# A change to a kernel

A Trainium2 kernel in Tile. Each change is traced through the code before it is run; then its result is given, and at the end why.

## The inputs

From the reference program:

~~~python
D_MODEL = 1024
BATCH = 1
SEQ = 1024
DEPTH = 1
MIX_WIDTH = D_MODEL
DA_WIDTH = MIX_WIDTH // 2
ML_WIDTH = MIX_WIDTH - DA_WIDTH
DA_HEADS = 4
DA_VDIM = DA_WIDTH // DA_HEADS
DA_QKDIM = DA_VDIM // 2
DA_QK_COLS = DA_HEADS * 2 * DA_QKDIM
ML_HEADS = 4
ML_DIM = ML_WIDTH // ML_HEADS
ML_CHUNK = 64
ML_CONV = 4
FFN_CONV = 3
D_FF = 2816
Q_BLOCK = 128
NORM_EPS = 1e-6
IN_SIZES = (DA_QK_COLS, DA_QK_COLS, DA_WIDTH, 2 * ML_WIDTH, ML_WIDTH, ML_WIDTH, ML_HEADS, ML_HEADS)
IN_COLS = DA_QK_COLS * 2 + DA_WIDTH + 4 * ML_WIDTH + 2 * ML_HEADS
kernel_name = "hybrid_diffattn_mlstm_convglu"
_first_inputs = setup_inputs
_narrow_inputs = setup_inputs
~~~

The reference program's inputs, by name, type and shape:

~~~text
x: float32 [1, 1024, 1024]
attn_norm_w: float32 [1, 1024]
w_in: float32 [1, 1024, 3592]
mlstm_conv_w: float32 [1, 4, 1024]
mlstm_conv_b: float32 [1, 1024]
mlstm_igate_b: float32 [1, 4]
mlstm_fgate_b: float32 [1, 4]
lambda_q1: float32 [1, 64]
lambda_k1: float32 [1, 64]
lambda_q2: float32 [1, 64]
lambda_k2: float32 [1, 64]
diff_norm_w: float32 [1, 128]
mlstm_norm_w: float32 [1, 512]
w_out: float32 [1, 1024, 1024]
ffn_norm_w: float32 [1, 1024]
w_up: float32 [1, 1024, 5632]
ffn_conv_w: float32 [1, 3, 5632]
ffn_conv_b: float32 [1, 5632]
w_down: float32 [1, 2816, 1024]
final_norm_w: float32 [1024]
~~~

## The kernel

This version passes the check below. Parts that the changes do not touch are left out, as marked.

~~~python
import math
from contextlib import ExitStack
import numpy as np
import concourse.bass as bass
import concourse.tile as tile
from concourse import bass_utils, mybir
from concourse._compat import with_exitstack
F32 = mybir.dt.float32
F32R = mybir.dt.float32r
I32 = mybir.dt.int32
AF = mybir.ActivationFunctionType
ALU = mybir.AluOpType
PSUM = bass.MemoryType.PSUM
P = 128
S = 1024
D = 1024
NT = S // P
KC = D // P
H = 4
DFF = 2816
NJ = DFF // P
EPS = 1e-6
LAM_INIT = 0.8 - 0.6 * math.exp(-0.3 * 0)
CK = 128 ** -0.5
BIG = 1.0e34
SLOPE = [2.0 ** (-8.0 * (h + 1) / H) for h in range(H)]
LEAD = 5
DLEAD = 4
LAST = ([0, 1, 2], [3])
HELD = 4
YB = 3
RSC = -2.0 ** -13
@with_exitstack
def tile_hybrid(ctx: ExitStack, tc: tile.TileContext, I: dict, out: bass.AP):
    nc = tc.nc
    V = nc.vector
    A = nc.scalar
    PE = nc.tensor
    GP = nc.gpsimd
    cp = ctx.enter_context(tc.tile_pool(name="cp", bufs=1))
    sp = ctx.enter_context(tc.tile_pool(name="sp", bufs=2))
    dp = ctx.enter_context(tc.tile_pool(name="dp", bufs=1, space=bass.MemoryType.DRAM))
    class Scope:
        def __init__(self, name, **kw):
            self.st = ExitStack()
            self.pool = self.st.enter_context(tc.tile_pool(name=name, bufs=1, reuse_waits="tile", **kw))
        def t(self, shape, dt=F32, tag=None, bufs=1):
            return self.pool.tile(shape, dt, name=tag, tag=tag, bufs=bufs)
        def close(self):
            self.st.close()
    wp = Scope("wp")
    def sm8(n=8, name="s8"):
        return sp.tile([P, n], F32, name=name, tag=name)
    def rsqrt(v, n, k=""):
        y = sm8(n, "rs_a" + k)
        V.tensor_scalar(y.bitcast(I32), v.bitcast(I32), -0.5, 1597463007.0, op0=ALU.mult, op1=ALU.add)
        for i in range(3):
            u = sm8(n, "rs_u" + k)
            V.tensor_tensor(u, y, y, op=ALU.mult)
            V.scalar_tensor_tensor(u, u, -0.5, v, op0=ALU.mult, op1=ALU.mult)
            y2 = sm8(n, f"rs_{i}" + k)
            V.scalar_tensor_tensor(y2, u, 1.5, y, op0=ALU.add, op1=ALU.mult)
            y = y2
        return y
    def meps(ss, n, width, k=""):
        v = sm8(n, "mv" + k)
        V.tensor_scalar(v, ss, 1.0 / width, EPS, op0=ALU.mult, op1=ALU.add)
        return v
    cst = cp.tile([P, 4, P], F32, name="cst")
    ident, tri, mask, sel = (cst[:, i, :] for i in range(4))
    par = cp.tile([P, 56], F32, name="par")
# ... lines 72 to 74 left out
    gb = cp.tile([P, 8], F32, name="gb")
    lm = cp.tile([64, 4], F32, name="lm")
    ones = cp.tile([P, P], F32, name="ones")
    GP.memset(ones, 1.0)
    fcw = cp.tile([P, 2 * NJ, 4], F32, name="fcw")
    first = cp.tile([P, 1], F32, name="first")
    A.activation(first, ones[:, 0:1], AF.Tanh)
    V.tensor_scalar(wos[:, 0:4], wos[:, 0:4], 1.0 - LAM_INIT, None, op0=ALU.mult)
    mixed = dp.tile([NT, P, D], F32, name="mixed")
    x2d = dp.tile([NT, P, D], F32, name="x2d")
    actd = dp.tile([NJ, P, S], F32, name="actd")
    def split(dst, src, loeng, scale=None):
        if scale is None:
            A.activation(dst[:, 0, :], src, AF.Copy)
            loeng.tensor_tensor(dst[:, 1, :], src, dst[:, 0, :].bitcast(F32), op=ALU.subtract)
        else:
            A.activation(dst[:, 0, :], src, AF.Copy, scale=scale)
            V.scalar_tensor_tensor(dst[:, 1, :], src, scale, dst[:, 0, :].bitcast(F32), op0=ALU.mult, op1=ALU.subtract)
    def wtile():
        return wp.t([P, 2, 512], F32R, "w", 8)
    HV = (slice(0, 512), slice(512, 1024))
    def wpiece(src, scale, loeng, alloc=wtile):
        f = wp.t([P, 1024], F32, "wf", 2)
        nc.sync.dma_start(f, src)
        hl = []
        for t in HV:
            dst = alloc()
            hl.append(dst)
            split(dst, f[:, t], loeng, scale)
        return hl
# ... lines 105 to 111 left out
    def getw(ahead):
        n = used[0]
        used[0] += 1
        while len(made) < min(n + 1 + ahead, len(specs)):
            made.append(wpiece(*specs[len(made)]))
        return made[n]
    def ahead(n):
        while len(made) < min(used[0] + n, len(specs)):
            made.append(wpiece(*specs[len(made)]))
    def mm3(ps, sh, sl, mh, ml, first, last):
        PE.matmul(ps, sh, mh, start=first, stop=False)
        PE.matmul(ps, sh, ml, start=False, stop=False)
        PE.matmul(ps, sl, mh, start=False, stop=last)
    def mm3b(ps, sh, sl, w, first, last):
        PE.matmul(ps, sh, w[:, 0, :], start=first, stop=False)
        PE.matmul(ps, sl, w[:, 0, :], start=False, stop=False)
        PE.matmul(ps, sh, w[:, 1, :], start=False, stop=last)
    px = Scope("px")
    pr0 = Scope("pr0", side="right")
    pq = Scope("pq", side="right")
    pa = Scope("pa", side="right")
    psA = Scope("psA", space=PSUM)
    flip = [0]
    def small(shape):
        flip[0] ^= 1
        return psA.t(shape, tag="sa" if flip[0] else "sb")
    def big(shape):
        return psA.t(shape, tag="big", bufs=2)
    def mmps():
        return psA.t([P, 512], tag="mm", bufs=2)
    def rotate(n):
        return (mmps, lambda: big([P, 512]), lambda: small([P, 512]))[n % 3]()
    def banks(n):
        if n % 2 == 0:
            b = [big([P, S]) for _ in range(2)]
            return [b[k // 2][:, HV[k % 2]] for k in range(4)]
        return [mmps(), mmps(), small([P, 512]), small([P, 512])]
    XS = [P, 2, 512]
    WHERE = {"B11": (0, 0), "B12": (0, 1), "B21": (1, 0), "B22": (1, 1)}
    xb, raw = {}, {}
    def xbt():
        return px.t(XS, F32R, "xb", 16)
    def load_raw(n, i, tile_, cuts=False):
        a, hf = WHERE[n]
        k = 4 * a + 2 * i
        for c in ([slice(0, 1), slice(1, 2)] if cuts else [slice(0, 2)]):
            nc.sync.dma_start(tile_[:, c, :], I["xT"][:, k + c.start:k + c.stop, HV[hf]])
            if cuts and c.start == 0:
                first_weights()
    def split_x(n, i, f):
        hi, lo = xbt(), xbt()
        for c in range(2):
            k = 4 * WHERE[n][0] + 2 * i + c
            A.activation(hi[:, c, :], f[:, c, :], AF.Copy, scale=anw[:, k:k + 1])
            V.scalar_tensor_tensor(lo[:, c, :], f[:, c, :], anw[:, k:k + 1], hi[:, c, :].bitcast(F32), op0=ALU.mult, op1=ALU.subtract)
        xb.setdefault(n, []).append((hi, lo))
    def block(n, kc):
        return tuple(t[:, kc % 2, :] for t in xb[n][kc // 2])
    def xpart(kc, hf):
        return block(("B11", "B21", "B12", "B22")[kc // 4 + 2 * hf], kc % 4)
    ssx = cp.tile([P, NT], F32, name="ssx")
    wgf = pa.t([P, 512], tag="s", bufs=1)
    wg = wgf[:, 0:KC * 8].rearrange("p (c g) -> p c g", g=8)
    def square(tt):
        f = pa.t([P, S], tag="gs") if tt in (1, 3) else pr0.t([P, S], tag="B0")
        nc.sync.dma_start(f, I["x"][tt])
        A.activation(f, f, AF.Square, accum_out=ssx[:, tt:tt + 1])
    def scale_raw(n):
        for i in range(2):
            for c in range(2):
                k = 4 * WHERE[n][0] + 2 * i + c
                x_ = raw[n][i][:, c, :]
                V.tensor_scalar(x_, x_, anw[:, k:k + 1], None, op0=ALU.mult)
    wl, wt_, wn = [], {}, [0]
    WAHEAD = 6
    def wload(*srcs, spare=False):
        f = pa.t([P, 1024], tag="ta", bufs=4) if spare else wp.t([P, 1024], F32, "wf", 2)
        for s_, t in zip(srcs, HV if len(srcs) == 2 else (slice(0, 1024),)):
            nc.sync.dma_start(f[:, t], s_)
        return f
    def wprep(n):
        while wn[0] < min(n, len(wl)):
            wl[wn[0]](wn[0])
            wn[0] += 1
    def wtake(k, ahead=WAHEAD):
        wprep(k + 1 + ahead)
        return wt_.pop(k)
    def put(k, src, loeng):
        wt_[k] = wtile()
        split(wt_[k], src, loeng)
    shared = {}
    def half_pair(k, j, hf):
        if k == 0:
            nc.sync.dma_start(shared["f"][:, HV[1]], I["w_st"][2][:, HV[0]])
        elif k == 8:
            shared["f"] = shared["f8"]
        elif j % 2 == 0:
            shared["f"] = wload(*(I["w_st"][2 * jj][:, HV[hf]] for jj in (j, j + 1)))
        f = shared["f"][:, HV[j % 2]]
        if k < 2:
            wt_[k] = wtile()
# ... lines 213 to 216 left out
    def first_weights():
        f = shared["f"] = wp.t([P, 1024], F32, "wf", 2)
        nc.sync.dma_start(f[:, HV[0]], I["w_st"][0][:, HV[0]])
    def o_piece(k, i):
        if i % 2 == 0:
            shared["f"] = wload(I["w_mv"][2, i // 2])
        put(k, shared["f"][:, HV[i % 2]], V)
    for hf in range(2):
        wl += [lambda k, j=j, hf=hf: half_pair(k, j, hf) for j in range(4)]
        wl += [lambda k, i=i: o_piece(k, i) for i in range(4 * hf, 4 * hf + 4)]
    PORD = {0: (7, 4, 5, 6, 3)}
    GT, UP = {}, {}
    def pair_piece(k, j, p):
        h0, h1 = HV
# ... lines 231 to 247 left out
    OORD = (7, 4, 5, 6, 3)
    held = {}
    def hold(i):
        d = held[i] = pr0.t([P, 1024], tag="B0") if i else pa.t([P, 1024], tag="ta", bufs=4)
        nc.sync.dma_start(d, I["w_mv"][0, i])
        return d
# ... lines 254 to 274 left out
    def sum_raw(d, x_, y):
        for i in range(2):
            (V if i else GP).tensor_tensor(raw[d][i], raw[x_][i], raw[y][i], op=ALU.subtract)
    def split_sum(n, src, alloc=xbt, loeng=V):
        for f in raw[src]:
            hi, lo = alloc(), alloc()
            A.activation(hi, f, AF.Copy)
            loeng.tensor_tensor(lo, f, hi.bitcast(F32), op=ALU.subtract)
            xb.setdefault(n, []).append((hi, lo))
    RAWT = {"B11": (pq, "mqk", 8), "B12": (pq, "mqk", 8), "B21": (pa, "ta", 4), "B22": (pa, "ta", 4)}
    def get_raw(n, i):
        sc, tag, b = RAWT[n]
        f = sc.t(XS, tag=tag, bufs=b)
        raw.setdefault(n, []).append(f)
        load_raw(n, i, f, (n, i) == ("B11", 0))
        return f
    for i in range(2):
        f = get_raw("B11", i)
        if i == 0:
            wprep(1)
        split_x("B11", i, f)
        wprep(2 + 2 * i)
    scale_raw("B11")
    nc.sync.dma_start(cst, I["cst"])
    nc.sync.dma_start(wg, I["wg"])
    wprep(6)
    for n in ("B21", "B12", "B22"):
        if n == "B22":
            shared["f8"] = wload(*(I["w_st"][2 * jj][:, HV[1]] for jj in (0, 1)))
        for i in range(2):
            f = get_raw(n, i)
        scale_raw(n)
        if n != "B12":
            split_sum(n, n)
        if n == "B12":
            sum_raw("B11", "B12", "B11")
        wprep(8)
    sum_raw("B12", "B22", "B12")
    sum_raw("B22", "B22", "B11")
    sum_raw("B21", "B21", "B22")
    square(0)
    UP[0] = px.t(XS, tag="xb", bufs=16).rearrange("p c t -> p (c t)")
    nc.sync.dma_start(UP[0], I["w_st"][1])
    for tt in range(1, NT):
        square(tt)
    nc.sync.dma_start(gb, I["gb"].partition_broadcast(P))
    nc.sync.dma_start(lm, I["lm"])
    nc.sync.dma_start(fcw, I["fcw"])
    wg16 = pa.t([P, KC, 16], F32R, "wg16")
    V.tensor_copy(wg16[:, :, 0:8], wg)
    V.tensor_tensor(wg16[:, :, 8:16], wg, wg16[:, :, 0:8].bitcast(F32), op=ALU.subtract)
    rstd = cp.tile([P, NT], F32, name="rstd")
    rstdc = cp.tile([P, NT], F32, name="rstdc")
    rstdh = cp.tile([P, NT], F32, name="rstdh")
    RB = pr0.t([P, S], tag="RB")
    def stats():
        r = rsqrt(meps(ssx, NT, D), NT)
        V.tensor_copy(rstd, r)
        V.tensor_scalar(rstdc, r, CK, None, op0=ALU.mult)
        V.tensor_scalar(rstdh, r, 0.5, None, op0=ALU.mult)
        for hf in range(2):
            rbp = small([P, 512])
            for i in range(4):
                tt = hf * 4 + i
                PE.transpose(rbp[:, i * P:(i + 1) * P], rstd[:, tt:tt + 1].broadcast_to([P, P]), ident)
            A.activation(RB[:, hf * 512:(hf + 1) * 512], rbp, AF.Copy)
    def st_mm(ps, w, kc, hf):
        wt = w[kc // 4]
        k = slice(kc % 4 * P, (kc % 4 + 1) * P)
        mm3(ps, wt[:, 0, k], wt[:, 1, k], *xpart(kc, hf), kc == 0, kc == KC - 1)
    PROD = {1: "B11", 2: "B21", 3: "B22", 4: "T4", 5: "T1", 6: "T2", 7: "T3"}
    G = [pq.t([P, S], tag="mqk", bufs=8) for _ in range(4)]
    U = {}
    Tt = [pq.t([P, 2, 512], tag="Tt", bufs=4) for _ in range(4)]
    gs = pa.t([16, S], tag="gs")
    nprod = [0]
    def add(dst, src, ps):
        V.tensor_tensor(dst, src, ps, op=ALU.add)
    def qk_mm(ps, w, p, kc):
        k = slice(kc * P, (kc + 1) * P)
        mm3(ps, w[:, 0, k], w[:, 1, k], *block(PROD[p], kc), kc == 0, kc == 3)
    def tok(tiles, tt):
        return tiles[tt // 2][:, tt % 2, :]
    def od_mm(p, k, n):
        pss = banks(n)
        for kc in range(4):
            w = wtake(k + kc)
            sh, sl = block(PROD[p], kc)
            for tt in range(4):
                t = slice(tt * P, (tt + 1) * P)
                mm3b(pss[tt], sh[:, t], sl[:, t], w, kc == 0, kc == 3)
        return pss
    def gates_mm(*blocks):
        gp = small([16, 512])
        for n, (b, c0) in enumerate(blocks):
            for kc in range(4):
                for m, x_ in enumerate(block(b, kc)):
                    PE.matmul(gp, wg16[:, c0 + kc, :], x_, start=(n, kc, m) == (0, 0, 0), stop=(n, kc, m) == (len(blocks) - 1, 3, 1))
        return gp
    k = 0
    for p in (1, 2):
        for j in (0, 2):
            pss = [rotate(p + j // 2 + 1 if p == 1 else 4 - j // 2) for _ in range(2)]
            ws = [wtake(k + i, 4 if k == 0 else WAHEAD) for i in range(2)]
            for kc in range(4):
                for ps, w in zip(pss, ws):
                    qk_mm(ps, w, p, kc)
            for i in range(2):
                g0, g1 = (G[j + i][:, t] for t in HV)
                if p == 1:
                    A.activation(g1, pss[i], AF.Copy)
                else:
                    add(g0, g1, pss[i])
            k += 2
        pss = od_mm(p, k, p)
        k += 4
        for tt in range(4):
            if p == 1:
                A.activation(tok(Tt, 4 + tt), pss[tt], AF.Copy)
            else:
                add(tok(Tt, tt), tok(Tt, 4 + tt), pss[tt])
        if p == 1:
            split_sum("T4", "B21", loeng=GP)
            split_sum("T3", "B12", lambda: pr0.t(XS, F32R, "vda", 4))
        gp = gates_mm(("B11", 0) if p == 1 else ("B21", 4))
        if p == 1:
            V.tensor_copy(gs[:, HV[0]], gp)
            V.tensor_copy(gs[:, HV[1]], gp)
            split_sum("T1", "B11")
        else:
            add(gs[:, HV[0]], gs[:, HV[0]], gp)
            split_sum("T2", "B22")
    def conv_qk(ct, u):
        V.tensor_tensor(u, u, RB, op=ALU.mult)
        acc = pa.t([P, S], tag="ta", bufs=4)
        A.activation(acc, u, AF.Identity, bias=mcb[:, ct:ct + 1], scale=mcw[:, ct, 3:4])
        for d in (1, 2, 3):
            V.scalar_tensor_tensor(acc[:, d:], u[:, :S - d], mcw[:, ct, 3 - d:4 - d], acc[:, d:], op0=ALU.mult, op1=ALU.add)
        A.activation(u, acc, AF.Silu)
    def sums(p, first, g1, u0, u1, ps):
        if first == 7:
            todo = {4: [(u0, u1)], 5: [(u1, u1), (g1, g1)], 6: [(u0, u0), (u1, u1), (g1, g1)], 3: [(g1, g1)]}
        else:
            todo = {6: [(g1, g1)], 7: [(u0, g1)], 5: [(u1, u0), (g1, g1)], 4: [(u0, u0)], 3: [(g1, g1)]}
        if (first, p) == (7, 7):
            add(u1, g1, ps)
            return
        for dst, src in todo[p]:
            add(dst, src, ps)
    for j in range(4):
        order = PORD.get(j, (6, 7, 5, 4, 3))
        U[j] = pq.t([P, S], tag="mqk", bufs=8)
        for n, p in enumerate(order):
            ps = rotate(5 * j + n)
            w = wtake(k)
            k += 1
            for kc in range(4):
                qk_mm(ps, w, p, kc)
            sums(p, order[0], G[j][:, HV[1]], *(U[j][:, t] for t in HV), ps)
            if (j, p) == (0, 6):
                stats()
        if j == 0:
            gp = gates_mm(("T1", 0), ("B22", 4))
            add(gs[:, HV[1]], gs[:, HV[1]], gp)
        conv_qk(2 * j, G[j])
        conv_qk(2 * j + 1, U[j])
        if j == 0:
            for tt in range(4):
                A.activation(tok(Tt, tt), tok(Tt, tt), AF.Tanh, scale=rstdh[:, tt:tt + 1])
    mq, mk = [[(G if ct % 2 == 0 else U)[ct // 2] for ct in r] for r in (range(4), range(4, 8))]
    def reload(n, tags):
        for i, tag in enumerate(tags):
            f = (pr0 if tag == "B0" else pa).t(XS, tag=tag)
            load_raw(n, i, f)
            split_x(n, i, f)
    vda = []
    def vda_scale():
        for tt in (4, 5, 6, 7, 0, 1, 2, 3):
            A.activation(tok(vda, tt), tok(vda, tt), AF.Copy, scale=rstd[:, tt:tt + 1])
        ahead(1)
    def od_product(n):
        p = OORD[n]
        pss = od_mm(p, k + 4 * n, n)
        if p == 7:
            vda.extend(pr0.t([P, 2, 512], tag="vda", bufs=4) for _ in range(4))
        with tc.high_priority():
            for tt in (2, 3, 0, 1) if n % 2 else range(4):
                sums(p, 7, tok(Tt, 4 + tt), tok(vda, tt), tok(vda, 4 + tt), pss[tt])
    od_product(0)
    od_product(1)
    gtp = small([P, NT, 16])
    for tt in range(NT):
        PE.transpose(gtp[:, tt, :], gs[:, tt * P:(tt + 1) * P], ident[0:16, 0:16])
    gt = pa.t([P, 512], tag="s", bufs=1)[:, 0:NT * 16].rearrange("p (t g) -> p t g", g=16)
    V.tensor_copy(gt, gtp)
    ga = pa.t([P, NT, 8], tag="ga")
    V.tensor_tensor(ga, gt[:, :, 0:8], gt[:, :, 8:16], op=ALU.add)
    V.tensor_tensor(ga, ga, rstd.unsqueeze(2).broadcast_to([P, NT, 8]), op=ALU.mult)
    V.tensor_tensor(ga, ga, gb.unsqueeze(1).broadcast_to([P, NT, 8]), op=ALU.add)
    def c32(name, pool=cp):
        return cp.tile([P, NT * H], F32, name=name) if pool is cp else pa.t([P, NT * H], tag=name)
    def v3(a):
        return a.rearrange("p (t h) -> p t h", h=H)
    it, lf, tmp = c32("it", pa), c32("lf", pa), c32("gtmp", pa)
    V.tensor_copy(v3(it), ga[:, :, 0:4])
    zf = ga[:, :, 4:8]
    V.scalar_tensor_tensor(v3(tmp), zf, -1.0, zf, op0=ALU.mult, op1=ALU.max)
    A.activation(tmp, tmp, AF.Exp, scale=-1.0)
    A.activation(tmp, tmp, AF.Ln, bias=1.0)
    V.scalar_tensor_tensor(v3(lf), zf, 0.0, v3(tmp), op0=ALU.min, op1=ALU.subtract)
    xb["B11"], xb["B21"], xb["B12"] = [], [], []
    reload("B11", ("gs", "gs"))
    od_product(2)
    reload("B21", ("gs", "gs"))
    od_product(3)
    reload("B12", ("gs", "gs"))
    rows, rowi = (pa.t([H, S], tag="ta", bufs=4) for _ in range(2))
    for dst, src in ((rows, lf), (rowi, it)):
        for hf in range(2):
            rp = small([H, 512])
            for i in range(4):
                tt = hf * 4 + i
                PE.transpose(rp[:, i * P:(i + 1) * P], src[:, tt * H:(tt + 1) * H], ident)
            V.tensor_copy(dst[:, hf * 512:(hf + 1) * 512], rp)
    V.tensor_tensor_scan(rowi, rows, rowi, 0.0, op0=ALU.add, op1=ALU.max)
    vda_scale()
    od_product(4)
    mwd = dp.tile([2, NT, H * P], F32, name="mwd")
    def to_rows(k, src):
        tp = small([NT * H, P])
        PE.transpose(tp, src, ident)
        r = pa.t([P, 512], tag="s", bufs=1)[0:NT * H, 0:P]
        V.tensor_copy(r, tp)
        nc.sync.dma_start(mwd[k].rearrange("t (h l) -> (t h) l", h=H), r)
    mbp = small([P, 2, 32])
    for tt in range(NT):
        PE.transpose(mbp[:, 0, tt * H:(tt + 1) * H], rowi[:, tt * P:(tt + 1) * P], ident[0:H, 0:H])
    PE.matmul(mbp[:, 1, :], tri, lf, start=True, stop=True)
    mb = pa.t([P, 2, 32], tag="mb")
    V.tensor_copy(mb, mbp)
    mep = small([P, 2, 32])
    PE.matmul(mep, sel, mb, start=True, stop=True)
    me = pa.t([P, 2, 32], tag="me")
    V.tensor_copy(me, mep)
    Me = c32("Me", pa)
    Mt, gg, wprev, wst, wla, emt = (c32(n) for n in ("Mt", "gg", "wprev", "wst", "wla", "emt"))
    V.tensor_tensor(Mt, mb[:, 0, :], mb[:, 1, :], op=ALU.subtract)
    to_rows(0, Mt)
    V.tensor_tensor(gg, it, mb[:, 1, :], op=ALU.subtract)
    V.tensor_tensor(Me, me[:, 0, :], me[:, 1, :], op=ALU.subtract)
    V.tensor_tensor(wst, gg, Me, op=ALU.subtract)
    A.activation(wst, wst, AF.Exp)
    GP.memset(wprev[:, :H], 0.0)
    V.tensor_tensor(wprev[:, H:], me[:, 0, :28], Mt[:, H:], op=ALU.subtract)
    A.activation(wprev[:, H:], wprev[:, H:], AF.Exp)
    to_rows(1, wprev)
    V.tensor_tensor(wla[:, H:], me[:, 0, :28], Me[:, H:], op=ALU.subtract)
    A.activation(wla[:, H:], wla[:, H:], AF.Exp)
    A.activation(emt, mb[:, 0, :], AF.Exp, scale=-1.0)
    lpr = cp.tile([64, 2], F32, name="lpr")
    V.tensor_tensor(lpr, lm[:, 0:2], lm[:, 2:4], op=ALU.mult)
    lps = small([P, 2])
    PE.matmul(lps, ones[0:64, :], lpr, start=True, stop=True)
    le = cp.tile([P, 2], F32, name="le")
    A.activation(le, lps, AF.Exp)
    nlam = cp.tile([P, 1], F32, name="nlam")
    V.tensor_scalar(nlam, le[:, 1:2], le[:, 0:1], -LAM_INIT, op0=ALU.subtract, op1=ALU.add)
    for tt in range(4, 8):
        A.activation(tok(Tt, tt), tok(Tt, tt), AF.Tanh, scale=rstdh[:, tt:tt + 1])
    pa.close()
    pb = Scope("pb", side="right")
    def mv_proj(w, tts, banks=None):
        pss = [b() for b in banks] if banks else [mmps() for _ in tts]
        for kc in range(KC):
            wt = w[kc // 2][kc % 2]
            for ps, tt in zip(pss, tts):
                t = slice(tt % 4 * P, (tt % 4 + 1) * P)
                sh, sl = xpart(kc, tt // 4)
                mm3b(ps, sh[:, t], sl[:, t], wt, kc == 0, kc == KC - 1)
        return zip(pss, tts)
    ORDER = ([0, 1], [2], [3], [4], [5], [6], [7])
    Cst = pb.t([P, 2, H, 129], tag="Cst")
    vext = []
    def mlstm_chunk(tt):
        ts_ = slice(tt * P, (tt + 1) * P)
        cs = slice(tt * H, (tt + 1) * H)
        DT, nf = pb.t([P, H, P], tag="DT", bufs=2), pb.t([P, H, P], tag="nf", bufs=2)
        ve = vext[tt // 2]
        Co, Cn = Cst[:, (tt + 1) % 2], Cst[:, tt % 2]
        nc.sync.dma_start(DT.rearrange("p h l -> p (h l)"), mwd[0, tt].partition_broadcast(P))
        V.tensor_tensor(DT, DT, mask.unsqueeze(1).broadcast_to([P, H, P]), op=ALU.add)
        for h in range(H):
            A.activation(DT[:, h, :], DT[:, h, :], AF.Exp, bias=gg[:, tt * H + h:tt * H + h + 1], scale=-1.0)
        if tt > 0:
            qw = pb.t([P, H, P], tag="qw")
            nc.sync.dma_start(qw.rearrange("p h l -> p (h l)"), mwd[1, tt].partition_broadcast(P))
            for h in range(H):
                V.tensor_tensor(qw[:, h, :], qw[:, h, :], mq[h][:, ts_], op=ALU.mult)
        if tt < NT - 1:
            kw = pb.t([P, H, P], tag="kw")
            ktp = psA.t([P, H, P], tag="sa")
            for h in range(H):
                PE.transpose(ktp[:, h, :], mk[h][:, ts_], ident)
            V.tensor_tensor(kw, ktp, wst[:, cs].unsqueeze(2).broadcast_to([P, H, P]), op=ALU.mult)
            cup = big([P, H, 256])
            for h in range(H):
                PE.matmul(cup[:, h, 0:129], kw[:, h, :], ve[:, tt % 2, h, :], start=True, stop=True)
            if tt == 0:
                V.tensor_copy(Cn, cup[:, :, 0:129])
# ... lines 584 to 587 left out
        for h in range(H):
            PE.matmul(stp[:, h, :], mk[h][:, ts_], mq[h][:, ts_], start=True, stop=True)
        V.tensor_tensor(DT, stp, DT, op=ALU.mult)
        dsb = sm8(4, "dsb")
        ss = sm8(4, "mss")
        nump = big([P, H, 256])
        for h in range(H):
            PE.matmul(nump[:, h, 0:129], DT[:, h, :], ve[:, tt % 2, h, :], start=True, stop=tt == 0)
            if tt > 0:
                PE.matmul(nump[:, h, 0:129], qw[:, h, :], Co[:, h, :], start=False, stop=True)
        V.tensor_copy(dsb, nump[:, :, 128])
        for h in range(H):
            A.activation(nf[:, h, :], nump[:, h, 0:128], AF.Square, accum_out=ss[:, h:h + 1])
        den, r = sm8(4, "den"), sm8(4, "mr")
        V.scalar_tensor_tensor(den, dsb, -1.0, dsb, op0=ALU.mult, op1=ALU.max)
        V.tensor_tensor(den, den, emt[:, cs], op=ALU.max)
        V.reciprocal(r, den)
        v = sm8(4, "mlv")
        V.tensor_tensor(v, r, r, op=ALU.mult)
        V.tensor_tensor(v, v, ss, op=ALU.mult)
        y = rsqrt(meps(v, 4, 128, "m"), 4, "m")
        f = sm8(4, "mlf")
        V.scalar_tensor_tensor(f, y, 0.5, r, op0=ALU.mult, op1=ALU.mult)
# ... lines 611 to 617 left out
        for ps, tt in mv_proj(w, tts, (bank, bank) if tts == ORDER[0] else None):
# ... lines 619 to 629 left out
    B0 = pr0.t([P, S], tag="B0")
# ... lines 631 to 633 left out
    def qk_units(h):
        hd = Head()
        def alloc():
            for n in ("qs0", "qs1", "ks0", "ks1", "kl"):
                setattr(hd, n, pat.t([P, S], F32R, n, 2))
        def proj(which, hf):
            if hf == 0:
                if which == "q":
# ... lines 642 to 663 left out
    def attn_scores(h, qt):
        hd = heads[h]
        L = (qt + 1) * P
# ... lines 667 to 688 left out
    def attn_out(h, qt):
        e = st[h]
        L = (qt + 1) * P
# ... lines 692 to 709 left out
        A.activation(o, ops, AF.Square, accum_out=e["ss"][:, qt:qt + 1])
# ... lines 711 to 716 left out
        V.tensor_tensor(v, r0, r0, op=ALU.mult)
# ... lines 718 to 720 left out
        V.tensor_tensor(f, y, r0, op=ALU.mult)
        o = e["O", q0 // 4][:, q0 % 4:q0 % 4 + n, :]
        GP.tensor_tensor(o, o, f.unsqueeze(2).broadcast_to([P, n, P]), op=ALU.mult)
        nc.sync.dma_start(mixed[q0:q1, :, h * P:(h + 1) * P].rearrange("t p d -> p t d"), o)
    x2 = []
    def mixT(tt, half, bank):
        m = pmx.t([P, 512], tag="mx", bufs=2)
        nc.sync.dma_start(m, mixed[tt, :, half * 512:(half + 1) * 512])
        tps = bank()
        for i in range(4):
            PE.transpose(tps[:, i * P:(i + 1) * P], m[:, i * P:(i + 1) * P], ident)
        t = pmx.t([P, 2, 512], F32R, "mxT", 2)
        A.activation(t[:, 0, :], tps, AF.Copy)
        V.tensor_tensor(t[:, 1, :], tps, t[:, 0, :].bitcast(F32), op=ALU.subtract)
        return t
    def oproj(t, w, hf, ps):
        for i in range(4):
            k = slice(i * P, (i + 1) * P)
            mm3b(ps, t[:, 0, k], t[:, 1, k], w[i][hf], i == 0, i == 3)
    w_oml = []
    def add_proj(tt, t, w):
        xx = x2[tt]
        for hf in range(2):
            ps = mmps()
            oproj(t, w, hf, ps)
            c = slice(hf * 512, (hf + 1) * 512)
            V.tensor_tensor(xx[:, c], xx[:, c], ps, op=ALU.add)
    def load_x2(tt):
        xx = px2.t([P, D], tag="x2a" if tt < 4 else "x2b", bufs=4)
        nc.sync.dma_start(xx, I["x"][tt])
        x2.append(xx)
    def oml_unit(tt):
        if tt == 0:
            w_oml.extend(getw(0) for i in range(4))
        load_x2(tt)
        add_proj(tt, mixT(tt, 1, mmps), w_oml)
# ... lines 757 to 784 left out
    V.tensor_scalar(fnw, fnw, RSC, None, op0=ALU.mult)
    def rms(xx, sq):
        ss = sm8(1, "ss2")
        A.activation(sq, xx, AF.Square, accum_out=ss)
        return newton(meps(ss, 1, D, "x"))
    def newton(v):
        y = sm8(1, "rx_0")
        V.tensor_scalar(y.bitcast(I32), v.bitcast(I32), -0.5, 1597463007.0, op0=ALU.mult, op1=ALU.add)
        for i, c in enumerate((3.0, 12.0, 768.0)):
            u, y2 = sm8(1, "rx_u"), sm8(1, f"rx_{i + 1}")
            V.scalar_tensor_tensor(u, y, v, y, op0=ALU.mult, op1=ALU.mult)
            V.scalar_tensor_tensor(y2, u, -c, y, op0=ALU.add, op1=ALU.mult)
            y = y2
        return y
    ys = {}
    def norm2a(tt):
        xx = x2[tt]
        nc.sync.dma_start(x2d[tt], xx)
        y = ys[tt] = px2.t([P, D], tag="y2", bufs=YB)
        r = rms(xx, y)
        V.scalar_tensor_tensor(y, xx, r, fnw, op0=ALU.mult, op1=ALU.mult)
    BS = [P, 4, 512]
    hb = {n: tuple(ph0.t(BS, F32R, "hb", 4) for _ in range(2)) for n in ("B11", "B21")}
    TS = [P, 2, 512]
    raw = {n: [phn.t(TS, tag="raw", bufs=5) for _ in range(2)] for n in ("R1", "R2")}
    def norm2b(tt):
        y = ys.pop(tt)
        hf, q = tt // 4, slice(tt % 4 * P, (tt % 4 + 1) * P)
        tps = big([P, KC, P]) if tt < NT - 1 else None
        t0, t1 = (tps[:, 0:4, :], tps[:, 4:8, :]) if tps is not None else (small([P, 4, P]) for _ in range(2))
        for i, tp in enumerate((t0, t1)):
            for c in range(4):
                kc = 4 * i + c
                PE.transpose(tp[:, c, :], y[:, kc * P:(kc + 1) * P], ident)
        t0, t1 = ([t[:, 0:2, :], t[:, 2:4, :]] for t in (t0, t1))
        if hf == 0:
            for n, r, tp in (("B11", "R1", t0), ("B21", "R2", t1)):
                for i in range(2):
                    hi, lo = (b[:, 2 * i:2 * i + 2, q] for b in hb[n])
                    A.activation(hi, tp[i], AF.Copy)
                    A.activation(raw[r][i][:, :, q], tp[i], AF.Copy)
                    V.tensor_tensor(lo, tp[i], hi.bitcast(F32), op=ALU.subtract)
            return
        if tt == 4:
            hb["B22"] = tuple(phn.t(BS, F32R, "B22" + n) for n in "hl")
            raw.update({n: [px2.t(TS, tag="x2a", bufs=4) for _ in range(2)] for n in ("R3", "R4")})
        for i in range(2):
            r1, r2, r3, r4 = (raw[n][i][:, :, q] for n in ("R1", "R2", "R3", "R4"))
            V.tensor_tensor(r1, t0[i], r1, op=ALU.subtract)
            V.tensor_tensor(r3, t1[i], r1, op=ALU.subtract)
        for i in range(2):
            r1, r2, r3, r4 = (raw[n][i][:, :, q] for n in ("R1", "R2", "R3", "R4"))
            hi, lo = (b[:, 2 * i:2 * i + 2, q] for b in hb["B22"])
            A.activation(r4, t1[i], AF.Copy)
            A.activation(hi, t1[i], AF.Copy)
            V.tensor_tensor(r4, r4, t0[i], op=ALU.subtract)
            V.tensor_tensor(lo, t1[i], hi.bitcast(F32), op=ALU.subtract)
            GP.tensor_tensor(r2, r2, r3, op=ALU.subtract)
    lot = [lambda: phn.t(TS, F32R, "raw", 5), lambda: px2.t(TS, F32R, "x2a", 4)]
    place = iter([0, 1, 1, 1, 1, 0, 0, 0])
    def split_sum(n):
        hb[n] = [], []
        for f in raw[{"T1": "R1", "T2": "R3", "T3": "R4", "T4": "R2"}[n]]:
            hi, lo = phn.t(TS, F32R, "th", 8), lot[next(place)]()
            A.activation(hi, f, AF.Copy)
            V.tensor_tensor(lo, f, hi.bitcast(F32), op=ALU.subtract)
            hb[n][0].append(hi)
            hb[n][1].append(lo)
    def block(n, kc):
        h, l = hb[n]
        return tuple(b[kc // 2][:, kc % 2, :] if isinstance(b, list) else b[:, kc, :] for b in hb[n])
    PROD = {1: "B11", 2: "B21", 3: "B22", 4: "T4", 5: "T1", 6: "T2", 7: "T3"}
    order = [(1, 0), (2, 0), (1, 1), (2, 1)] + [(p, j) for j in range(2) for p in (6, 7, 5, 4, 3)]
    order += [(p, j) for j in range(2, NJ) for p in (1, 2, 6, 7, 5, 4, 3)]
    gate, upw, sums, wsp = {}, {}, {}, {}
    def prep(n):
        p, j = order[n]
        h0, h1 = HV
        if p == 1:
            gate[j] = wp.t([P, 1024], F32, "wf", 2)
            nc.sync.dma_start(gate[j], I["w_up"][j, 0])
            src = gate[j][:, h0]
        elif p == 2:
            src = gate[j][:, h1]
        else:
            if j not in upw:
                g, u = gate[j], pf.t([P, 1024], F32, "wu", 2)
                nc.sync.dma_start(u, I["w_up"][j, 1])
                s1, s2 = (pf.t([P, 512], F32, "s", 4) for _ in range(2))
                GP.tensor_tensor(s1, u[:, h0], u[:, h1], op=ALU.add)
                GP.tensor_tensor(s2, s1, g[:, h0], op=ALU.subtract)
                GP.tensor_tensor(u[:, h0], g[:, h0], u[:, h0], op=ALU.subtract)
                upw[j] = u
                sums[j] = (s1, s2)
            if p == 3:
                GP.tensor_tensor(gate[j][:, h1], gate[j][:, h1], sums[j][1], op=ALU.subtract)
            src = {3: gate[j][:, h1], 4: upw[j][:, h1], 5: sums[j][0], 6: sums[j][1], 7: upw[j][:, h0]}[p]
        dst = wsp[n] = wtile()
        split(dst, src, V if j < 2 or p < 3 else GP)
    prepped = [0]
    def prep_to(n):
        while prepped[0] < min(n, len(order)):
            prep(prepped[0])
            prepped[0] += 1
    UG, UU = {}, {}
    def product(n):
        p, j = order[n]
        prep_to(n + 1)
        w = wsp.pop(n)
        ps = (mmps, lambda: big([P, 512]), lambda: small([P, 512]))[n % 3 if n >= 4 else n % 2]()
        for kc in range(4):
            k = slice(kc * P, (kc + 1) * P)
            mm3(ps, w[:, 0, k], w[:, 1, k], *block(PROD[p], kc), kc == 0, kc == 3)
        if p == 1:
            UG[j] = px2.t([P, S], tag="x2b", bufs=4)
        elif p == 7:
            UU[j] = px2.t([P, S], tag="x2b", bufs=4)
        g0, g1 = (UG[j][:, t] for t in HV)
        u0, u1 = (UU[j][:, t] for t in HV) if j in UU else (None, None)
        if p == 1:
            A.activation(g1, ps, AF.Copy)
        for dst, src in {2: [(g0, g1)], 6: [(g1, g1)], 7: [(u0, g1)], 5: [(u1, u0), (g1, g1)], 4: [(u0, u0)], 3: [(g1, g1)]}.get(p, []):
            V.tensor_tensor(dst, src, ps, op=ALU.add)
        if p == 3:
            gated(j)
    def conv(j, which, u):
        cw = fcw[:, which * NJ + j, :]
        y = px2.t([P, S], tag="y2", bufs=YB)
        A.activation(y, u, AF.Identity, bias=cw[:, 3:4], scale=cw[:, 2:3])
        V.scalar_tensor_tensor(y[:, 1:], u[:, :S - 1], cw[:, 1:2], y[:, 1:], op0=ALU.mult, op1=ALU.add)
        V.scalar_tensor_tensor(y[:, 2:], u[:, :S - 2], cw[:, 0:1], y[:, 2:], op0=ALU.mult, op1=ALU.add)
        return y
    def gated(j):
        yg = conv(j, 0, UG.pop(j))
        A.activation(yg, yg, AF.Silu)
        yu = conv(j, 1, UU.pop(j))
        V.tensor_tensor(yg, yg, yu, op=ALU.mult)
        (A if j == NJ - 1 else nc.sync).dma_start(actd[j], yg)
    w_da = [getw(0) for i in range(4)]
    bank = lambda: small([P, 512])
    units = [(tt, 1, w_oml) for tt in range(NT - HELD, NT)] + [(tt, 0, w_da) for tt in range(NT)]
    for tt in range(NT - HELD, NT):
        load_x2(tt)
    nxt = mixT(*units[0][:2], mmps)
    for n, (tt, half, w) in enumerate(units):
        if n == HELD:
            prep_to(2)
        cur = nxt
        if n + 1 < len(units):
            nxt = mixT(*units[n + 1][:2], bank)
        add_proj(tt, cur, w)
        if half == 0:
            norm2a(tt)
            if tt:
                norm2b(tt - 1)
    prep_to(4)
    for n in range(4):
        product(n)
        if n == 0:
            with tc.high_priority():
                norm2b(NT - 1)
    pmx.close()
    pf = Scope("pf")
    for n, b in enumerate(("T2", "T3", "T1", "T4")):
        split_sum(b)
        prep_to(5 + n)
    for n in range(4, len(order)):
        prep_to(n + LEAD)
        product(n)
    wdown, acts = (v.rearrange("(i k) p c -> k p i c", k=2) for v in (I["w_down"], actd))
    FAM = {"A11": (acts, 0, 0), "A12": (acts, 1, 0), "A21": (acts, 0, 1), "A22": (acts, 1, 1)}
    FAM.update({"B11": (wdown, 0, 0), "B12": (wdown, 0, 1), "B21": (wdown, 1, 0), "B22": (wdown, 1, 1)})
    CH = (range(0, 6), range(6, 11))
    blk = {}
    def load(tl, *parts):
        for at, c, name, i0, i1 in parts:
            src, k, h = FAM[name]
            lo = CH[c][0]
            nc.sync.dma_start(tl[:, at:at + i1 - i0, :], src[k, :, lo + i0:lo + i1, HV[h]])
            for i in range(i0, i1):
                blk[c, name, i] = tl[:, at + i - i0, :]
    def hbt():
        return ph0.t(BS, F32R, "hb", 4).bitcast(F32)
    load(hbt(), (0, 0, "A11", 0, 4))
    load(hbt(), (0, 0, "B11", 0, 4))
    load(hbt(), (0, 0, "A11", 4, 6), (2, 0, "B11", 4, 6))
    load(hbt(), (0, 0, "A12", 0, 4))
    pf.close()
    px2.close()
    phn.close()
    pd = Scope("pd")
    def fam(tag, n=6):
        return pd.t([P, n, 512], tag=tag)
    x2 = [pd.t([P, D], tag="x2", bufs=8) for _ in range(NT)]
    fin = pd.t([P, D], tag="fin")
    acc = {(1, tt): pd.t([P, 512], tag="acc1", bufs=4) for tt in range(4)}
    w2 = [pd.t([P, 2, 512], F32R, "w2", 2) for _ in range(2)]
    f1, f2 = fam("f1", 4), fam("f2", 4)
    acc.update({(7, tt): pd.t([P, 512], tag="acc7", bufs=4) for tt in range(4)})
    f3, f4, f5, f6 = (fam(f"f{i}") for i in (3, 4, 5, 6))
    load(f1, (0, 0, "B21", 0, 4))
    for i in range(0, 6, 2):
        load(f4, (i, 0, "B12", i, i + 2))
        load(f3, (i, 0, "A21", i, i + 2))
    load(f2, (0, 0, "A12", 4, 6), (2, 0, "B21", 4, 6))
    load(f5, (0, 0, "B22", 0, 6))
    for tt in range(4):
        nc.sync.dma_start(x2[tt], x2d[tt])
    load(f6, (0, 0, "A22", 0, 6))
    for tt in range(4, NT):
        nc.sync.dma_start(x2[tt], x2d[tt])
    nc.sync.dma_start(fin, I["final_norm"].partition_broadcast(P))
    V.tensor_scalar(fin, fin, RSC, None, op0=ALU.mult)
    OPS = {1: ("A11", "B11"), 2: ("A12", "B21"), 7: ("A11", "B12"), 5: ("A21", "B11"), 6: ("A11", "B11"), 4: ("A22", "B21"), 3: ("A12", "B22")}
    SUMS = {2: (("B11", "B12", "B11", ALU.subtract), ("A11", "A11", "A21", ALU.subtract)),
            7: (("B12", "B22", "B12", ALU.subtract), ("A21", "A21", "A22", ALU.add)),
            6: (("A11", "A22", "A11", ALU.subtract), ("B11", "B22", "B11", ALU.subtract)),
            4: (("B21", "B21", "B11", ALU.subtract), ("A12", "A12", "A11", ALU.subtract))}
    steps = [(c, p, i) for c in range(2) for p in (1, 2, 7, 5, 6, 4, 3) for i in range(len(CH[c]))]
    dops, ext = {}, []
    dp_ = [0]
    def dprep_to(n):
        while dp_[0] < min(n, len(steps)):
            c, p, i = steps[dp_[0]]
            for dst, x, y, op in SUMS.get(p, ()):
                (V if (c, p, dst) == (0, 2, "B11") else GP).tensor_tensor(blk[c, dst, i], blk[c, x, i], blk[c, y, i], op=op)
            last = (c, p) == (1, 3) and i > 2
            if last and not ext:
                e4, e3 = pd.t([P, 6, 512], F32R, "f4"), pd.t([P, 6, 512], F32R, "f3")
                ext.extend([e4[:, 0:2, :], e4[:, 2:4, :], e4[:, 4:6, :], e3[:, 0:2, :]])
            at = (lambda: w2.pop(0) if w2 else pd.t([P, 2, 512], F32R, "w2", 2)) if dp_[0] % 5 == 4 else wtile
            dops[dp_[0]] = [ext.pop(0) if last else at() for _ in range(2)]
            for dst, name in zip(dops[dp_[0]], OPS[p]):
                split(dst, blk[c, name, i], V)
            dp_[0] += 1
    def dmm(ps, k, tt, first, last):
        s_, m_ = dops[k]
        t = slice(tt * P, (tt + 1) * P)
        mm3b(ps, s_[:, 0, t], s_[:, 1, t], m_, first, last)
    def add(dst, x, y=None):
        V.tensor_tensor(dst, dst if y is None else x, x if y is None else y, op=ALU.add)
    def evac(c, p, tt, ps):
        h0, h1 = HV
# ... lines 1028 to 1030 left out
        elif p in (1, 7):
            add(acc[p, tt], ps)
        for dst in {1: [c11], 2: [c11], 5: [c12, c22], 6: [acc[1, tt]], 4: [c21], 3: [c12]}.get(p, ()):
# ... lines 1034 to 1040 left out
    def half(tt, h, part):
        j = pd.t([P, 512], tag="junk", bufs=2)
        A.activation(j, x2[tt][:, HV[h]], AF.Square, accum_out=part)
    part1, part2 = cp.tile([P, NT], F32, name="part1"), cp.tile([P, NT], F32, name="part2")
    def half1(tt, h):
        half(tt, h, part1[:, tt:tt + 1])
        xx = x2[tt][:, HV[h]]
        GP.tensor_tensor(xx, xx, fin[:, HV[h]], op=ALU.mult)
# ... lines 1049 to 1053 left out
        for tt in tts:
# ... lines 1055 to 1062 left out
        for i, tt in enumerate(tts):
# ... lines 1064 to 1073 left out
        c, p, _ = steps[k]
# ... lines 1075 to 1123 left out
    def stat(w):
        return w.reshape(KC, P, -1, P).transpose(2, 1, 0, 3)
    def mov(w):
        return w.reshape(4, 2, P, 512).transpose(0, 2, 1, 3).reshape(4, P, 1024)
# ... lines 1128 to 1135 left out
    wu = np.asarray(i["w_up"])[0]
    a["w_up"] = np.stack([stat(wu[:, :DFF]), stat(wu[:, DFF:])], 1).reshape(NJ, 2, P, 1024)
    a["w_down"] = np.asarray(i["w_down"])[0].reshape(NJ, P, 1024)
    def col(v):
        return np.asarray(v).reshape(-1, P).T
# ... lines 1141 to 1157 left out
def kernel(**inputs):
    import concourse.bacc as _bacc
    from concourse.bass_utils import run_bass_kernel_spmd as _run
    arrays = {f"in_{k}_dram": v for k, v in layout(inputs).items()}
    nc = _bacc.Bacc("TRN2", target_bir_lowering=False, num_devices=1)
    I = {k[3:-5]: nc.dram_tensor(k, v.shape, mybir.dt.from_np(v.dtype), kind="ExternalInput").ap() for k, v in arrays.items()}
    out = nc.dram_tensor("out_0_dram", (NT, P, D), F32, kind="ExternalOutput").ap()
    with tile.TileContext(nc) as tc:
        tile_hybrid(tc, I, out)
    r = _run(nc, [arrays], core_ids=[0])
    return r.results[0]["out_0_dram"].reshape(1, S, D)
~~~

## The check

Each version is built for the chip and then run in the instruction-level simulator with its race detector on. The run must end, and the outputs must be finite and agree with the reference within bounds. A version can fail by a data race, a semaphore race, a deadlock, NaN or inf, wrong values, a read of memory that it has not written, or a refusal by the build. The simulator fills memory that was never written with NaN and refuses most reads of bytes that still belong to an earlier tile. Tile gives a tile its slot at its first write; tiles of one tag take their slots in the order in which the code first writes them, while other ready work may be reordered; a deadlock over slots is found when the kernel is built. The race detector takes semaphore waits and drains, with what follows from them, as order. Queue order serves between TensorE's matmuls and transposes, except in the row-tile case below; on another engine it does not order a compute instruction's write after an earlier compute instruction's read, whatever the distance. It also counts as data races, when nothing orders them, two engines on one PSUM bank and 32-partition quadrant, reads included; two matmuls from different row tiles of one tiling mode into one bank and quadrant; and two Pool instructions in which different Q7 cores both read or both write the same 16 partitions, the cores being counted from each operand's start partition. A wait on an engine's compute instruction covers its earlier compute instructions. Most reads of SBUF or PSUM bytes last written under another tensor's name are refused, padding included.

## Change 1, to the kernel above

~~~diff
--- before.py
+++ after.py
@@ -315,8 +315,12 @@
     square(0)
     UP[0] = px.t(XS, tag="xb", bufs=16).rearrange("p c t -> p (c t)")
     nc.sync.dma_start(UP[0], I["w_st"][1])
-    for tt in range(1, NT):
-        square(tt)
+    SQ = {2: 2, (0, 0, 7): 1, (0, 0, 4): 1, (0, 0, 5): 1, (0, 0, 6): 1}
+    left = list(range(1, NT))
+    def squares(n):
+        for _ in range(n):
+            square(left.pop(0))
+    squares(1)
     nc.sync.dma_start(gb, I["gb"].partition_broadcast(P))
     nc.sync.dma_start(lm, I["lm"])
     nc.sync.dma_start(fcw, I["fcw"])
@@ -376,6 +380,7 @@
         for j in (0, 2):
             pss = [rotate(p + j // 2 + 1 if p == 1 else 4 - j // 2) for _ in range(2)]
             ws = [wtake(k + i, 4 if k == 0 else WAHEAD) for i in range(2)]
+            squares(SQ.get((p, j), 0))
             for kc in range(4):
                 for ps, w in zip(pss, ws):
                     qk_mm(ps, w, p, kc)
@@ -386,7 +391,12 @@
                 else:
                     add(g0, g1, pss[i])
             k += 2
+            if (p, j) == (2, 0):
+                gp = gates_mm(("B11", 0))
+                V.tensor_copy(gs[:, HV[0]], gp)
+                V.tensor_copy(gs[:, HV[1]], gp)
         pss = od_mm(p, k, p)
+        squares(SQ.get(p, 0))
         k += 4
         for tt in range(4):
             if p == 1:
@@ -396,12 +406,10 @@
         if p == 1:
             split_sum("T4", "B21", loeng=GP)
             split_sum("T3", "B12", lambda: pr0.t(XS, F32R, "vda", 4))
-        gp = gates_mm(("B11", 0) if p == 1 else ("B21", 4))
         if p == 1:
-            V.tensor_copy(gs[:, HV[0]], gp)
-            V.tensor_copy(gs[:, HV[1]], gp)
             split_sum("T1", "B11")
         else:
+            gp = gates_mm(("B21", 4))
             add(gs[:, HV[0]], gs[:, HV[0]], gp)
             split_sum("T2", "B22")
     def conv_qk(ct, u):
@@ -428,10 +436,11 @@
             ps = rotate(5 * j + n)
             w = wtake(k)
             k += 1
+            squares(SQ.get((0, j, p), 0))
             for kc in range(4):
                 qk_mm(ps, w, p, kc)
             sums(p, order[0], G[j][:, HV[1]], *(U[j][:, t] for t in HV), ps)
-            if (j, p) == (0, 6):
+            if (j, p) == (0, 3):
                 stats()
         if j == 0:
             gp = gates_mm(("T1", 0), ("B22", 4))
@@ -854,28 +863,35 @@
         h, l = hb[n]
         return tuple(b[kc // 2][:, kc % 2, :] if isinstance(b, list) else b[:, kc, :] for b in hb[n])
     PROD = {1: "B11", 2: "B21", 3: "B22", 4: "T4", 5: "T1", 6: "T2", 7: "T3"}
-    order = [(1, 0), (2, 0), (1, 1), (2, 1)] + [(p, j) for j in range(2) for p in (6, 7, 5, 4, 3)]
-    order += [(p, j) for j in range(2, NJ) for p in (1, 2, 6, 7, 5, 4, 3)]
+    order = [(1, 0), (2, 0), (1, 1), (2, 1), (1, 2)] + [(p, j) for j in range(2) for p in (6, 7, 5, 4, 3)]
+    order += [(p, j) for j in range(2, NJ) for p in (1, 2, 6, 7, 5, 4, 3) if (p, j) != (1, 2)]
     gate, upw, sums, wsp = {}, {}, {}, {}
+    def up_sums(j):
+        h0, h1 = HV
+        g, u = gate[j], pf.t([P, 1024], F32, "wu", 2)
+        nc.sync.dma_start(u, I["w_up"][j, 1])
+        s1, s2 = (pf.t([P, 512], F32, "s", 4) for _ in range(2))
+        GP.tensor_tensor(s1, u[:, h0], u[:, h1], op=ALU.add)
+        GP.tensor_tensor(s2, s1, g[:, h0], op=ALU.subtract)
+        GP.tensor_tensor(u[:, h0], g[:, h0], u[:, h0], op=ALU.subtract)
+        upw[j] = u
+        sums[j] = (s1, s2)
     def prep(n):
         p, j = order[n]
         h0, h1 = HV
-        if p == 1:
+        if (p == 1) != (j == 2) and p < 3:
             gate[j] = wp.t([P, 1024], F32, "wf", 2)
             nc.sync.dma_start(gate[j], I["w_up"][j, 0])
+        if p == 1 and j == 2:
+            src = pf.t([P, 512], F32, "s", 4)
+            nc.sync.dma_start(src, I["w_up"][j, 0][:, h0])
+        elif p == 1:
             src = gate[j][:, h0]
         elif p == 2:
             src = gate[j][:, h1]
         else:
             if j not in upw:
-                g, u = gate[j], pf.t([P, 1024], F32, "wu", 2)
-                nc.sync.dma_start(u, I["w_up"][j, 1])
-                s1, s2 = (pf.t([P, 512], F32, "s", 4) for _ in range(2))
-                GP.tensor_tensor(s1, u[:, h0], u[:, h1], op=ALU.add)
-                GP.tensor_tensor(s2, s1, g[:, h0], op=ALU.subtract)
-                GP.tensor_tensor(u[:, h0], g[:, h0], u[:, h0], op=ALU.subtract)
-                upw[j] = u
-                sums[j] = (s1, s2)
+                up_sums(j)
             if p == 3:
                 GP.tensor_tensor(gate[j][:, h1], gate[j][:, h1], sums[j][1], op=ALU.subtract)
             src = {3: gate[j][:, h1], 4: upw[j][:, h1], 5: sums[j][0], 6: sums[j][1], 7: upw[j][:, h0]}[p]
@@ -938,17 +954,20 @@
             if tt:
                 norm2b(tt - 1)
     prep_to(4)
+    pmx.close()
+    pf = Scope("pf")
     for n in range(4):
         product(n)
         if n == 0:
             with tc.high_priority():
+                prep_to(6)
                 norm2b(NT - 1)
-    pmx.close()
-    pf = Scope("pf")
     for n, b in enumerate(("T2", "T3", "T1", "T4")):
         split_sum(b)
-        prep_to(5 + n)
-    for n in range(4, len(order)):
+        prep_to(6 + n)
+        if n == 0:
+            product(4)
+    for n in range(5, len(order)):
         prep_to(n + LEAD)
         product(n)
     wdown, acts = (v.rearrange("(i k) p c -> k p i c", k=2) for v in (I["w_down"], actd))
@@ -983,11 +1002,10 @@
     acc.update({(7, tt): pd.t([P, 512], tag="acc7", bufs=4) for tt in range(4)})
     f3, f4, f5, f6 = (fam(f"f{i}") for i in (3, 4, 5, 6))
     load(f1, (0, 0, "B21", 0, 4))
-    for i in range(0, 6, 2):
-        load(f4, (i, 0, "B12", i, i + 2))
-        load(f3, (i, 0, "A21", i, i + 2))
+    load(f4, (0, 0, "B12", 0, 6))
+    load(f5, (0, 0, "B22", 0, 6))
     load(f2, (0, 0, "A12", 4, 6), (2, 0, "B21", 4, 6))
-    load(f5, (0, 0, "B22", 0, 6))
+    load(f3, (0, 0, "A21", 0, 6))
     for tt in range(4):
         nc.sync.dma_start(x2[tt], x2d[tt])
     load(f6, (0, 0, "A22", 0, 6))
~~~

### Trace

1. Hunks, in order.
 - a: seven `square(tt)` calls become a list `left = [1..7]`, popped by `squares(n)` under the table `SQ`. Touches tags "gs" (pa), "B0" (pr0) and `ssx`.
 - b: `squares(SQ.get((p, j), 0))` enters the p/j loop.
 - c: the B11 gates and the two copies into `gs` move to `(p, j) == (2, 0)`. `squares(SQ.get(p, 0))` comes after `od_mm`.
 - d: the old gates position keeps only the B21 call for p = 2.
 - e: `squares` enters the pair loop, and `stats()` moves from (0, 6) to (0, 3).
 - f: product (1, 2) moves to index 4 of `order`. `up_sums` is factored out, and the (1, 2) source gets its own "s" tile.
 - g: `pmx.close()` and `pf` move ahead of products 0 to 3. `prep_to` counts change, and product(4) runs early.
 - h: loads of f4, f5 and f3 become whole loads in another order.

2. Hunk a by hand. `SQ = {2: 2, (0, 0, 7): 1, (0, 0, 4): 1, (0, 0, 5): 1, (0, 0, 6): 1}`. The direct `squares(1)` takes tt = 1. In the first loop the keys looked up are (1,0), (1,2), (2,0), (2,2), none of them in the table, so 0 each. After `od_mm` the key p = 1 gives 0 and p = 2 gives 2, so tt = 2 and 3. In the pair loop j = 0 follows `PORD[0] = (7, 4, 5, 6, 3)`: 7 takes tt = 4, 4 takes 5, 5 takes 6, 6 takes 7. The total is 1 + 2 + 4 = 7, so `left` ends empty and never underflows. Column 0 comes from the untouched `square(0)`. `stats()` at (0, 3), the last of the order, comes after all eight in code, so every column of `ssx` has a writer before the read.

3. Buffers of the moved squares. `f = pa.t([P, S], tag="gs") if tt in (1, 3) else pr0.t([P, S], tag="B0")`. `Scope.t` defaults to `bufs=1`, so "gs" has one slot. The tile `gs = pa.t([16, S], tag="gs")` has the same tag. Question: in what order are the three "gs" tiles first written?
 - Before the change: square(1), square(3), then `gs` at its first copy.
 - After the change: square(1) at the top. `gs` is first written by `V.tensor_copy(gs[:, HV[0]], gp)` at (2, 0). square(3) comes after `od_mm` of p = 2, later in code than that copy.
 So square(3)'s DMA needs the slot while `gs` holds it. It gets the slot only when every accessor of `gs` is done.

4. Accessors of `gs` after that point: `add(gs[:, HV[0]], gs[:, HV[0]], gp)` for p = 2; `add(gs[:, HV[1]], gs[:, HV[1]], gp)` after the j = 0 loop, with gp from `gates_mm(("T1", 0), ("B22", 4))`; and the transposes into `gtp`, after od_product(1). Does any of these depend on square(3)? If none did, the DMA would merely be late.
 - `stats()` reads all of `ssx` through `meps(ssx, NT, D)`, column 3 included. That column is written by `A.activation(f, f, AF.Square, accum_out=ssx[:, tt:tt + 1])` on square(3)'s tile, so `rstd` waits for square(3).
 - `stats()` then takes `rbp = small([P, 512])` twice. `small` flips between "sa" and "sb", so one `rbp` falls on each tag, one slot each. Both are first written by `PE.transpose(... rstd ...)`, which needs `rstd`.
 - `gates_mm(("T1", 0), ...)` then takes `gp = small([16, 512])`, on "sa" or "sb", later in code than both. Tiles of one tag are first written in code order, so this gp cannot be written before its `rbp` has been written and released.

5. The cycle. square(3)'s DMA waits for the release of `gs`. That release waits for the HV[1] add, which waits for the T1/B22 gates in a "sa" or "sb" slot. Those gates wait behind `rbp`, which waits for `rstd`, which waits for `ssx` column 3, written from square(3)'s tile. Can reordering break it? The tag orders on "gs" and on "sa"/"sb" are fixed by the code, and the other links are data dependences, so no schedule of ready work avoids it. The `gtp` transposes give a second such link, since `gtp` is also a `small` tile after `stats()`.
 Could `gs` sit elsewhere? `gs` is created once, before the loop; no second buffer exists, and the later `reload(..., ("gs", "gs"))` uses the same one-slot tag. The cycle stands.

6. Remaining squares: 2, 4, 5, 6, 7 on "B0", one slot. Each is released after its Square. The printed later "B0" users, `hold(i)` and `B0 = pr0.t(...)`, have `hold` call sites that are not printed, so nothing is claimed there.

7. Hunk c, B11 operands. Of 16 "xb" slots, B11, B21, B22 take 12 and `UP[0]` one. T4 takes four more, so its last tile needs a released slot, and B11's last reader is now the gates at (2, 0), after `split_sum("T4", ...)` in code. Does that gate need T4? It reads `block("B11", kc)` and `wg16`, and the preceding (2, 0) matmuls read B21, so T4's last write is only later. No second cycle shows in the printed lines; `half_pair` and `od_piece` are partly left out.

8. Hunk f. `(p == 1) != (j == 2) and p < 3`: (1, 0) true, (2, 0) false, (1, 2) false, (2, 2) true. So `gate[2]` is loaded at (2, 2), before `up_sums(2)` reads it, and (1, 2) reads its own DMA-filled "s" tile. `order` keeps 7 × NJ entries, with (1, 2) once. Of the product tiles on "x2b", which has four slots, `UG[2]` is the third and `UU[0]` the fourth; `UU[1]` then waits on `UG[0]`, popped in gated(0) before it. This is sound.

9. Hunk g. No printed use of `pmx` follows the unit loop: `norm2b` uses `big`, `small`, `phn`, `px2`. `pf` exists before `prep_to(6)` reaches index 4's "s" tile, and index 5, (6, 0), calls `up_sums(0)` with `gate[0]` loaded. Hunk h: `load` with (0, 0, "B12", 0, 6) sets the same `blk` entries, at = i. Both close.

10. Weighing. The cycle of steps 3 to 5 rests on printed lines only, holds on every schedule, and is met when the kernel is built. Nothing else found competes with it. The forecast is a deadlock over the "gs" slot, reported at the build.

Verdict before the run: it deadlocks (chance of passing: 4 in 100).

### Result

The version deadlocked.

~~~text
DeadlockException: Deadlock detected!
Tile gs_553 (needed by I-554, InstDMACopy from kernel.py::177) is waiting for a slot of tag 'gs' (without tag= or offset=, a tile's tag is its name) of pool 'pa' (bufs=1); all of that tag's slots are held by gs_231.
Tile B0_995 (needed by I-996, InstDMACopy from kernel.py::252) is waiting for a slot of tag 'B0' (without tag= or offset=, a tile's tag is its name) of pool 'pr0' (bufs=1); all of that tag's slots are held by B0_831.
Tile wf_1033 (needed by I-1034, InstDMACopy from kernel.py::190) is waiting for a slot of tag 'wf' (without tag= or offset=, a tile's tag is its name) of pool 'wp' (bufs=2); all of that tag's slots are held by wf_829, wf_939.
Tile mm_903 (needed by I-907, InstMatmult from kernel.py::122) is waiting for a slot of tag 'mm' (without tag= or offset=, a tile's tag is its name) of pool 'psA' (bufs=2); all of that tag's slots are held by mm_776, mm_828.
Tile big_992 (needed by I-1001, InstMatmult from kernel.py::122) is waiting for a slot of tag 'big' (without tag= or offset=, a tile's tag is its name) of pool 'psA' (bufs=2); all of that tag's slots are held by big_793, big_921.
Tile w_904 (needed by I-905, InstActivation from kernel.py::88) is waiting for a slot of tag 'w' (without tag= or offset=, a tile's tag is its name) of pool 'wp' (bufs=8); all of that tag's slots are held by w_535, w_620, w_760, w_777, w_812, w_838, w_870, w_887.
If the tiles on a line above must be live at the same time, raise bufs= for their tag or give some of them another tag.
  line 1183, in kernel: with tile.TileContext(nc) as tc:
~~~

## Trying a fix

Steps 3 to 5 found it: gs_553 is the tile of `square(3)`, and gs_231, the holder of the one "gs" slot, is the gates tile `gs`. The repair tried here keeps `square(3)` off that slot; "B0" already serves the other delayed squares.

~~~diff
--- before.py
+++ after.py
@@ -174,5 +174,5 @@
     wg = wgf[:, 0:KC * 8].rearrange("p (c g) -> p c g", g=8)
     def square(tt):
-        f = pa.t([P, S], tag="gs") if tt in (1, 3) else pr0.t([P, S], tag="B0")
+        f = pa.t([P, S], tag="gs") if tt == 1 else pr0.t([P, S], tag="B0")
         nc.sync.dma_start(f, I["x"][tt])
         A.activation(f, f, AF.Square, accum_out=ssx[:, tt:tt + 1])
~~~

`square(1)` still precedes `gs` on "gs". On "B0" the squares 0, 2, 3, 4, 5, 6 and 7 now follow one another, each released by its own Square without waiting for the gates or `stats()`. No tag gains size or slots. Left-out callers of `hold` could put a longer-lived "B0" tile between them, though those pieces likely come later. A fault in the moved products or loads could also have been hidden, but none shows. Chance of passing: 86 in 100.

The patched version passed the check.

The pass confirms the cause: with `square(3)` off "gs", the build completes. The patch cures the fault for the check and keeps the delayed squares. It gives up a separate buffer, so `square(3)`'s load must wait for `square(2)`'s Square to release "B0". Taking `square(3)` before the copies at `(2, 0)` would be another place to mend, which was not run. The guess about `hold` stays unproven, as does each hunk alone, and the patched version was not run on a chip.

## Why change 1 failed

The rule that decides it is Tile's, as given with the check: a slot is taken at first write, and tiles of one tag are first written in code order. Before the change the protection was the code order: both squares on this tag were first written ahead of the gates tile, so neither waited for its release.

On a chip. The build stops while the instructions are being ordered, so no program exists and nothing reaches a chip.

The trace in hindsight. Step 3 decided it, by asking in what order the three "gs" tiles are first written; steps 4 and 5 closed the ring through `stats()` and `small`.

Recounted: 1 + 2 + 4 = 7 squares; 12 + 1 + 4 = 17 "xb" tiles against 16 slots; 5 + 10 + 139 = 154 = 7 × 22 entries in `order`. Two details are false, and neither bears on the verdict. Step 7 names `od_piece`, which no printed line has; beside `half_pair` it is `pair_piece` that is partly left out. Step 1 says that the load of f5 becomes whole; it was whole before and only moves.

Step 7 left the partly printed weight pieces open and step 6 the callers of `hold`; the pass of the patched version shows no deadlock there, but not the order of those lines. No "sa" or "sb" tile is listed in the message, so the `small` link rests on the code. The first failure could not test the f, g and h hunks of steps 8 and 9, since the build stopped first. The patched version carries them and passed, which tests them together and none alone.

To carry over. When a buffer fill is moved later in a kernel, list every tile on its tag in the new order of first writes. Check that the tile whose slot it must take, with one slot the tile just ahead of it, can be released without anything that waits, by data or by the order of another tag, for the moved fill.
